# A change to a kernel

A Trainium2 kernel in raw Bass. Each change is traced through the code before it is run; then its result is given, and at the end why.

## The inputs

From the reference program:

~~~python
D_MODEL = 1024
BATCH = 1
SEQ = 1024
DEPTH = 1
CHUNK = 64
HEAD_DIM = 64
NORM_EPS = 1e-6
SB_HEADS = 4
SB_BLOCK = 128
SWA_HEADS = 4
SWA_KV_HEADS = 2
SWA_GROUP = SWA_HEADS // SWA_KV_HEADS
SWA_WINDOW = 128
SWA_WINDOW_CHUNKS = SWA_WINDOW // CHUNK
GLA_HEADS = 4
GLA_DK = 64
GLA_DV = 128
GLA_GATE_RANK = 16
GLA_GATE_TAU = 16.0
SB_W = SB_HEADS * HEAD_DIM
SWA_QW = SWA_HEADS * HEAD_DIM
SWA_KVW = SWA_KV_HEADS * HEAD_DIM
GLA_KW = GLA_HEADS * GLA_DK
GLA_VW = GLA_HEADS * GLA_DV
MIX_W = SB_W + SWA_QW + GLA_VW
IN_SPLITS = (SB_W, SB_W, SB_W, SWA_QW, SWA_KVW, SWA_KVW, GLA_KW, GLA_KW, GLA_VW, GLA_VW, GLA_GATE_RANK)
IN_W = sum(IN_SPLITS)
PEER_HEADS = 8
PEER_KEYS = 128
PEER_EXPERTS = PEER_KEYS * PEER_KEYS
PEER_DQ = 256
PEER_TOPK = 16
PEER_TOKEN_BLOCK = 128
kernel_name = "hybrid_sb_swa_gla_peer_trunk"
F32 = jnp.float32
_drawn_inputs = setup_inputs
def setup_inputs(seed: int = 0) -> dict:
    key = jax.random.key(seed)
    ks = jax.random.split(key, 20)
    n = jax.random.normal
    L, D = DEPTH, D_MODEL
    return {
        "x": n(ks[0], (BATCH, SEQ, D), F32),
        "c": n(ks[1], (BATCH, D), F32),
        "w_ada": n(ks[2], (L, D, 6 * D), F32) * (0.3 * D ** -0.5),
        "b_ada": n(ks[3], (L, 6 * D), F32) * 0.01,
        "g_norm_mix": 1.0 + 0.02 * n(ks[4], (L, D), F32),
        "w_in": n(ks[5], (L, D, IN_W), F32) * D ** -0.5,
        "g_q": 1.0 + 0.02 * n(ks[6], (L, HEAD_DIM), F32),
        "g_k": 1.0 + 0.02 * n(ks[7], (L, HEAD_DIM), F32),
        "sinks": 0.5 * n(ks[8], (L, SWA_HEADS), F32),
        "w_gla_a": n(ks[9], (L, GLA_GATE_RANK, GLA_KW), F32) * GLA_GATE_RANK ** -0.5,
        "b_gla_a": 0.01 * n(ks[10], (L, GLA_KW), F32),
        "g_mix_out": 1.0 + 0.02 * n(ks[11], (L, MIX_W), F32),
        "w_out": n(ks[12], (L, MIX_W, D), F32) * MIX_W ** -0.5,
        "g_norm_ffn": 1.0 + 0.02 * n(ks[13], (L, D), F32),
        "w_peer_q": n(ks[14], (L, D, PEER_HEADS * PEER_DQ), F32) * D ** -0.5,
        "peer_keys": n(ks[15], (L, 2, PEER_KEYS, PEER_DQ // 2), F32) * (PEER_DQ // 2) ** -0.5,
        "peer_u": n(ks[16], (L, PEER_EXPERTS, D), F32) * D ** -0.5,
        "peer_v": n(ks[17], (L, PEER_EXPERTS, D), F32),
    }
def setup_inputs(seed=0):
    import zlib
    import numpy as np
    out = dict(_drawn_inputs(seed))
    spreads = {}
    factors = {'b_ada': 3.414,
     'g_norm_mix': 6.988,
     'g_q': 8.0,
     'g_k': 8.0,
     'sinks': 8.0,
     'w_gla_a': 3.623,
     'b_gla_a': 64.0,
     'g_mix_out': 21.594,
     'g_norm_ffn': 26.198}
    for name, (base, spread) in spreads.items():
        noise = np.random.default_rng([zlib.crc32(name.encode()), seed]).standard_normal(out[name].shape)
        drawn = base * np.exp(spread * noise) if base else spread * noise
        out[name] = __import__('jax').numpy.asarray(drawn.astype(out[name].dtype))
    for name, factor in factors.items():
        out[name] = (out[name] * factor).astype(out[name].dtype)
    return out
~~~

## The kernel

This version passes the check below. Parts that the changes do not touch are left out, as marked.

~~~python
from contextlib import ExitStack
import numpy as np
import concourse.bass as bass
from concourse import mybir
F32 = mybir.dt.float32
F32R = mybir.dt.float32r
BF16 = mybir.dt.bfloat16
U32 = mybir.dt.uint32
ALU = mybir.AluOpType
ACT = mybir.ActivationFunctionType
AX = mybir.AxisListType
LINE = 512
P = 128
T = 1024
NT = T // P
D = 1024
KD = D // P
HALF = 512
EPS = 1e-6
HD = 64
H = 4
DV = 128
# ... lines 23 to 25 left out
TAU = 16.0
# ... lines 27 to 32 left out
TMW = 256
# ... lines 34 to 37 left out
NA = 4
NB_TILES = NT - NA
TA = NA * P
TBD = NB_TILES * P
# ... lines 42 to 44 left out
        self.eng, self.sem, self.n = eng, sem, 0
# ... lines 46 to 59 left out
def allocators(nc, ctx):
    def sb(name, shape, dt=F32):
        return ctx.enter_context(nc.sbuf_tensor(name, shape, dt, align_bytes=LINE if dt is F32R else 32))
    def ps(name, shape, dt=F32):
        return ctx.enter_context(nc.psum_tensor(name, shape, dt))
# ... lines 65 to 68 left out
class Norm:
    def __init__(self, nc, ctx, k, src, which, hi, lo, tag):
        sb, ps, sem = allocators(nc, ctx)
        self.nc, self.k, self.src, self.which, self.hi, self.lo = nc, k, src, which, hi, lo
# ... lines 73 to 80 left out
        self.turned = ps(tag + "turned", [P, 2, KD, P])
# ... lines 82 to 86 left out
    def columns(self, parts, n):
        per = NT // len(parts)
        return parts[n // per][:, :, n % per * P:(n % per + 1) * P]
    def load(self, sp, n):
        if n >= 4:
            sp.wait_ge(self.normed, n - 3)
        sp.dma_start(self.x[:, n % 4], self.src[n * P:(n + 1) * P, :]).then_inc(self.x_in[n % 4], 16)
    def deviation(self, act, n):
# ... lines 95 to 100 left out
        self.nc.scalar.activation(self.std[:, n:n + 1], self.ssq[:, n:n + 1], ACT.Sqrt, bias=self.eps[:, 0:1],
                                  scale=1.0 / D).then_inc(self.std_ready, 1)
    def split_high(self, act, n):
        act.wait_ge(self.full_ready, n + 1)
        self.nc.scalar.activation(self.columns(self.hi, n), self.full[:, n % 2], ACT.Copy).then_inc(self.hi_ready, 1)
# ... lines 106 to 125 left out
    def split_low(self, pool, n):
        pool.wait_ge(self.hi_ready, n + 1)
        self.nc.gpsimd.tensor_tensor(self.columns(self.lo, n), self.full[:, n % 2],
                                     self.columns(self.hi, n).bitcast(F32), ALU.subtract).then_inc(self.lo_ready, 1)
# ... lines 130 to 154 left out
def adaln_and_norm(nc, k, d, constants, hi, lo):
    with ExitStack() as ctx:
        sb, ps, sem = allocators(nc, ctx)
        norm = Norm(nc, ctx, k, d["x"], 0, (hi,), (lo,), "n1_")
        HJ = KD // 2
        BUF = 4
# ... lines 161 to 169 left out
        w_in = [sem(f"ada_w_in{b}") for b in range(BUF)]
        const_in, c_in, small_in, c_sig_ready, c_ready, row_ready, row_taken, vec = map(sem, (
# ... lines 172 to 253 left out
def project_in(nc, k, d, hi, lo, fm, tm, wide_row):
    with ExitStack() as ctx:
        sb, ps, sem = allocators(nc, ctx)
        raw = sb("w_in_raw", [P, 2, KD * TMW])
        whi = sb("w_in_hi", [P, 2, KD * TMW], F32R)
        wlo = sb("w_in_lo", [P, KD * TMW], F32R)
# ... lines 260 to 278 left out
        ada_used, row_ready, row_taken, vec, act_vec = map(sem, (
# ... lines 280 to 287 left out
        PAIRS = NTM // 2
# ... lines 289 to 325 left out
        with nc.Block(no_gpsimd_drain=True) as block:
# ... lines 327 to 352 left out
            def _(act):
# ... lines 354 to 357 left out
                def exponentials(g):
# ... lines 359 to 362 left out
                    nc.scalar.activation(decay[:, g].rearrange("p (t n) -> p t n", t=NT), ends, ACT.Exp,
                                         scale=1.0 / TAU).then_inc(e_ready, 1)
# ... lines 365 to 542 left out
def stick_breaking(nc, k, d, fm, tm, o, w_out, clear):
    HQ = NT // 2
    PAIRS = H // 2
    units = [(pair, half, j) for pair in range(PAIRS) for half in (1, 0) for j in range(HQ * half + HQ - 1, -1, -1)]
# ... lines 547 to 564 left out
    with ExitStack() as ctx:
        sb, ps, sem = allocators(nc, ctx)
# ... lines 567 to 583 left out
        with nc.Block(no_gpsimd_drain=True) as block:
# ... lines 585 to 720 left out
            def _(pool):
# ... lines 722 to 726 left out
                def scale(m, part):
# ... lines 728 to 767 left out
            def _(act):
# ... lines 769 to 778 left out
                for u in range(len(units)):
# ... lines 780 to 786 left out
                    if u == SQRT_AT:
                        act.wait_ge(eps_ready, 1)
                        act.wait_ge(summed, NT)
                        nc.scalar.activation(std[:, :, H:2 * H], ssq[:, :, H:2 * H], ACT.Sqrt, bias=eps[:, 0:1],
                                             scale=1.0 / HD)
                        nc.scalar.activation(std[:, :, 2 * H:], ssq[:, :, 2 * H:], ACT.Sqrt, bias=eps[:, 0:1],
                                             scale=1.0 / DV).then_inc(rooted, 1)
                        load_exp_and_ln(nc)
                act.wait_ge(head_summed, 2 * H - 1)
                nc.scalar.activation(std[:, :, 0:H], ssq[:, :, 0:H], ACT.Sqrt, bias=eps[:, 0:1],
                                     scale=1.0 / HD).then_inc(head_rooted, 1)
def sliding_window(nc, k, d, tm, o):
    W2 = 2 * P
    with ExitStack() as ctx:
        sb, ps, sem = allocators(nc, ctx)
# ... lines 802 to 814 left out
        raw = ps("sw_raw", [P, H, W2])
        turned = ps("sw_turned", [P, 2 * H, P])
# ... lines 817 to 941 left out
def gated_linear(nc, k, d, fm, tm, decays, o, clear):
    with ExitStack() as ctx:
        sb, ps, sem = allocators(nc, ctx)
# ... lines 945 to 961 left out
        gl_in, kend_ready, kt_ready, k_ready, upd_ready, state_ready, score_ready, att_ready, out_ready, out_taken, \
            zeroed, square_ready, ssq_ready, std_ready, rstd_ready, qk_steps = map(sem, (
# ... lines 964 to 968 left out
        with nc.Block() as block:
# ... lines 970 to 989 left out
            def _(pe):
# ... lines 991 to 1004 left out
                def scores(m):
# ... lines 1006 to 1012 left out
                    mm.then_inc(score_ready, 1)
# ... lines 1014 to 1042 left out
            def _(act):
                for g in range(2):
                    act.wait_ge(kt_ready, g + 1)
                    nc.scalar.activation(kend[:, :, g * P:(g + 1) * P], big[:, g].rearrange("p (t c) -> p t c", t=NT),
                                         ACT.Copy).then_inc(k_ready, 1)
                act.wait_ge(ssq_ready, NT)
                nc.scalar.activation(ssq[:], ssq[:], ACT.Sqrt, bias=eps[:, 0:1], scale=1.0 / HD).then_inc(std_ready, 1)
                for m in range(NT):
                    act.wait_ge(out_ready, m + 1)
                    nc.scalar.activation(o[:, m, 512:T].rearrange("p (g r c) -> p r g c", g=2, r=2), out, ACT.Copy).then_inc(out_taken, 1)
            @block.vector
            def _(dve):
# ... lines 1055 to 1079 left out
                for m in range(NT):
# ... lines 1081 to 1086 left out
                    dve.wait_ge(score_ready, m + 1)
# ... lines 1088 to 1091 left out
def split_in_place(nc, ctx, name, shape, side="left"):
    start = -(-nc.sbuf_base // LINE) * LINE
    raw = ctx.enter_context(nc.sbuf_tensor(name, shape, F32, side=side, align_bytes=LINE))
    low = nc.alloc_sbuf_tensor_at(name + "_low", shape, F32R, offset=nc.sbuf_top if side == "right" else start)
    return raw, low
# ... lines 1097 to 1100 left out
        sb, _, sem = allocators(nc, ctx)
# ... lines 1102 to 1113 left out
class OutWeights:
    def __init__(self, d, first, arrived):
        self.d, self.first, self.arrived = d, first, arrived
# ... lines 1117 to 1123 stand in the diff
        PIECES = 4
        KQ = KD // PIECES
        hi = sb("po_hi", [P, 2, KD, P], F32R)
# ... lines 1127 to 1139 stand in the diff
            = map(sem, ("po_turned_ready", "po_hi_ready", "po_lo_ready", "po_whi_ready", "po_wlo_ready", "po_y_ready",
                        "po_gated_ready", "po_x1_ready", "po_stored", "n2_ssq_ready", "n2_std_ready", "n2_rstd_ready",
                        "n2_normed", "n2_turned_ready", "n2_full_ready", "n2_hi_ready", "n2_lo_ready", "n2_eps_ready"))
        units = [(s, 2 * p + b) for p in range(NT // 2) for s in range(2) for b in range(2)]
        ends = [units.index((1, t)) for t in range(NT)]
        def rows(a, t):
            return a[t * P:(t + 1) * P, :]
        def columns(parts, t):
            return parts[t // NA][:, :, t % NA * P:(t % NA + 1) * P]
        def slot(t):
            return x[:, t % SLOTS]
        def blocks(t):
            return x[:, t % SLOTS].rearrange("p (k c) -> p k c", k=KD)
        with nc.Block(no_gpsimd_drain=True) as block:
            @block.sync
            def _(sp):
                w_out.load(sp, 1, raw[1])
                for t in range(NT):
# ... lines 1158 to 1164 stand in the diff
                    pool.wait_ge(x1_ready, ends[t] + 1)
                    pool.dma_start(rows(x1, t), o[:, t]).then_inc(stored, 16)
                def split_low(t):
                    pool.wait_ge(hi2_ready, t + 1)
# ... lines 1169 to 1178 stand in the diff
                def split_w(s, q):
# ... lines 1180 to 1186 stand in the diff
                        act.wait_ge(y_ready, ends[t - 2] + 1)
                    nc.scalar.activation(hi[:, t % 2], turned[:, t % 2], ACT.Copy).then_inc(hi_ready, 1)
                def deviation(t):
                    act.wait_ge(x1_ready, ends[t] + 1)
                    nc.scalar.activation(slot(t), o[:, t], ACT.Square, accum_out=ssq[:, t:t + 1]).then_inc(ssq_ready, 1)
                    act.wait_ge(ssq_ready, t + 1)
                    nc.scalar.activation(std[:, t:t + 1], ssq[:, t:t + 1], ACT.Sqrt, bias=eps[:, 0:1],
                                         scale=1.0 / D).then_inc(std_ready, 1)
                def modulated_high(t):
                    act.wait_ge(full_ready, t + 1)
                    nc.scalar.activation(columns(his, t), blocks(t), ACT.Copy).then_inc(hi2_ready, 1)
                split_w(0, 0)
                split_high(0)
                for q in range(1, PIECES):
                    split_w(0, q)
                split_high(1)
                for q in range(PIECES):
                    split_w(1, q)
                act.wait_ge(eps_ready, 1)
                for p in range(0, NT, 2):
# ... lines 1207 to 1212 stand in the diff
                        deviation(t)
                modulated_high(NT - 2)
                modulated_high(NT - 1)
            @block.vector
            def _(dve):
# ... lines 1218 to 1224 stand in the diff
                    if t >= 2:
                        dve.wait_ge(y_ready, ends[t - 2] + 1)
                    nc.vector.tensor_tensor(lo[:, t % 2], turned[:, t % 2], hi[:, t % 2].bitcast(F32),
                                            ALU.subtract).then_inc(lo_ready, 1)
                def residual(n):
                    s, t = units[n]
                    at = slice(s * HALF, (s + 1) * HALF)
                    dve.wait_ge(y_ready, n + 1)
                    nc.vector.tensor_tensor(o[:, t, at], y[:, n % 2], k.gate1[:, at], ALU.mult).then_inc(gated_ready, 1)
                    dve.wait_ge(gated_ready, n + 1)
                    dve.wait_ge(x_in[t % SLOTS], 16 * (t // SLOTS + 1))
                    nc.vector.tensor_tensor(o[:, t, at], o[:, t, at], x[:, t % SLOTS, at], ALU.add).then_inc(x1_ready, 1)
                def normalise(t):
                    dve.wait_ge(std_ready, t + 1)
                    nc.vector.reciprocal(rstd[:, t:t + 1], std[:, t:t + 1]).then_inc(rstd_ready, 1)
                    dve.wait_ge(rstd_ready, t + 1)
                    nc.vector.tensor_scalar(slot(t), o[:, t], rstd[:, t:t + 1], None, ALU.mult).then_inc(normed, 1)
# ... lines 1242 to 1248 stand in the diff
                split_w(0, 0)
                split_low(0)
                for q in range(1, PIECES):
                    split_w(0, q)
                split_low(1)
                for q in range(PIECES):
                    split_w(1, q)
                for p in range(0, NT, 2):
# ... lines 1257 to 1260 left out
                    for b in range(2):
                        residual(2 * p + 2 + b)
                        if p + b + 2 < NT:
                            split_low(p + b + 2)
# ... lines 1265 to 1270 stand in the diff
                    if t >= 2:
                        pe.wait_ge(lo_ready, t - 1)
                    for j in range(KD):
                        mm = nc.tensor.transpose(turned[:, t % 2, j], o[:, t, j * P:(j + 1) * P], k.ident[:])
# ... lines 1275 to 1284 stand in the diff
                for n, (s, t) in enumerate(units):
                    if s == 0:
                        pe.wait_ge(lo_ready, t + 1)
                    if n >= 2:
                        pe.wait_ge(gated_ready, n - 1)
# ... lines 1290 to 1296 stand in the diff
                    mm.then_inc(y_ready, 1)
                    if s == 0:
                        if t + 2 < NT:
                            turn(t + 2)
# ... lines 1301 to 1307 stand in the diff
    def __init__(self, nc, ctx, d, hi, lo, acts, tag, inputs):
        sb, ps, sem = allocators(nc, ctx)
        self.nc, self.src, self.hi, self.lo, self.acts = nc, d["peer_u"], hi, lo, acts
        self.u, self.uhi, self.ulo = inputs.u, inputs.uhi, inputs.ulo
        self.out = sb(tag + "act", [P, 2, TA])
        self.ps = ps(tag + "dots", [P, 2, TA])
# ... lines 1314 to 1317 left out
    def load(self, sp, n, c):
        src = self.src[n] if isinstance(n, int) else self.src[bass.ds(n, 1)].rearrange("a p k i -> (a p) k i")
        sp.dma_start(self.u[:, c], src).then_inc(self.u_in[c], 16)
    def load_first(self, sp):
        self.load(sp, 0, 0)
        self.load(sp, 1, 1)
    def load_and_store(self, sp, n, c, more):
        if more:
            sp.wait_ge(self.ulo_ready, n + 1)
            self.load(sp, n + 2, c)
# ... lines 1328 to 1333 left out
    def split_high(self, act, n, c, turn, first):
        act.wait_ge(self.u_in[c], 16 * turn + 16)
        if not first:
            act.wait_ge(self.dots_ready, n - 1)
        self.nc.scalar.activation(self.uhi[:, c], self.u[:, c], ACT.Copy).then_inc(self.uhi_ready, 1)
    def split_low(self, dve, n, c, first):
        dve.wait_ge(self.uhi_ready, n + 1)
        if not first:
            dve.wait_ge(self.dots_ready, n - 1)
        for kk in (slice(0, KD // 2), slice(KD // 2, KD)):
            last = self.nc.vector.scalar_tensor_tensor(self.ulo[:, c, kk], self.uhi[:, c, kk].bitcast(F32), -1.0,
                                                       self.u[:, c, kk], ALU.mult, ALU.add)
        last.then_inc(self.ulo_ready, 1)
# ... lines 1347 to 1350 left out
        for kk in range(KD):
# ... lines 1352 to 1355 left out
        for kk in range(KD):
# ... lines 1357 to 1359 left out
    def gelu(self, act, n, c, turn, first):
# ... lines 1361 to 1363 left out
        self.nc.scalar.activation(self.out[:, c], self.ps[:, c], ACT.Gelu).then_inc(self.gelu_ready, 1)
class ExpertInputs:
    def __init__(self, nc, ctx, d):
        sem = allocators(nc, ctx)[2]
        def sb(name, shape, dt=F32):
            return ctx.enter_context(nc.sbuf_tensor(name, shape, dt, side="right", align_bytes=LINE if dt is F32R else 32))
# ... lines 1370 to 1385 left out
    def high_u(self, act, c, turn):
        act.wait_ge(self.u_in[c], 16 * turn + 16)
        self.nc.scalar.activation(self.uhi[:, c], self.u[:, c], ACT.Copy).then_inc(self.uhi_ready, 1)
    def low_u(self, dve, n, c):
        dve.wait_ge(self.uhi_ready, n + 1)
        for kk in (slice(0, KD // 2), slice(KD // 2, KD)):
# ... lines 1392 to 1397 left out
class RouteInputs:
    def __init__(self, nc, ctx, d):
# ... lines 1400 to 1410 stand in the diff
    WIDE = ROWS * TOPK
    CAND = WIDE + (TOPK - ROWS) * SHORT
    assert all((a + 1) * (b + 1) > TOPK for a in range(ROWS, TOPK) for b in range(SHORT, TOPK))
    LOWEST = -3.0e38
# ... lines 1415 to 1420 stand in the diff
        dense_gate = sb("ro_dense_gate", [P, NB_TILES, P])
# ... lines 1422 to 1429 stand in the diff
        top = sb("ro_top", [P, 2, NT, TOPK])
        top_at = sb("ro_top_at", [P, 2, NT, TOPK], U32)
# ... lines 1432 to 1440 left out
        pick = sb("ro_pick", [P, NT, TOPK, TOPK], BF16)
        equal = sb("ro_equal", [P, PH * TOPK * TOPK])
# ... lines 1443 to 1452 stand in the diff
        gate_placed = [sem(f"ro_gate_placed{t}") for t in range(NB_TILES)]
        stream.stores = [(a, 16 * KEYS // 2) for a in ahead.stored]
        TAIL = range(PH * PER_HEAD, KEYS)
        with nc.Block(no_gpsimd_drain=True) as block:
            @block.sync
            def _(sp):
# ... lines 1459 to 1462 left out
                sp.wait_ge(lo_ready, 2)
                sp.dma_start(raw[:], d["w_peer_q"][1]).then_inc(w_in, 16)
                chunks(0)
                with sp.Fori(1, PH - 1) as h:
                    sp.wait_ge(lo_ready, 2 * h + 2)
                    sp.dma_start(raw[:], d["w_peer_q"][bass.ds(h + 1, 1)].rearrange("a p b k c -> (a p) b k c")).then_inc(w_in, 16)
# ... lines 1469 to 1479 left out
            def _(pool):
                elements = scratch[:].rearrange("a i t -> (a i t)").unsqueeze(1)
                places = dense_place[:].rearrange("p q t -> p (q t)")
                def split(h, p):
                    pool.wait_ge(hi_ready, 2 * h + p + 1)
                    nc.gpsimd.tensor_tensor(wlo[:, p], raw[:, p], whi[:, p].bitcast(F32),
                                            ALU.subtract).then_inc(lo_ready, 1)
                def place_gates(h):
# ... lines 1488 to 1491 left out
                    for q in range(TOPK * h, TOPK * h + TOPK):
                        for t in range(NB_TILES):
                            i = q * NB_TILES + t
                            nc.gpsimd.indirect_dma_start(
# ... lines 1496 to 1503 stand in the diff
                            split(h + 1, p)
                    if h:
# ... lines 1506 to 1508 left out
                    pool.wait_ge(gate_placed[t], 16 * P)
            @block.tensor
# ... lines 1511 to 1528 stand in the diff
                    pe.wait_ge(qT_ready, 2 * h + p + 1)
                    if not first or p:
                        pe.wait_ge(score_ready, 2 * h + p)
                    for t in range(NT):
                        mm = nc.tensor.matmul(s_ps[:, t], qT[:, p, t * P:(t + 1) * P], keys[:, p],
                                              start=True, stop=True)
                    mm.then_inc(s_ready, 1)
# ... lines 1536 to 1538 left out
                def head(h, first):
                    queries(h, 0, first)
                    if not first:
                        dots(h, 0, first)
                    queries(h, 1, first)
# ... lines 1544 to 1555 left out
            def _(act):
                def split(h, p):
                    act.wait_ge(w_in, 16 * h + 16)
                    nc.scalar.activation(whi[:, p], raw[:, p], ACT.Copy).then_inc(hi_ready, 1)
                def head(h, first, last):
                    def queries(p):
# ... lines 1562 to 1568 stand in the diff
                            act.wait_ge(score_used, h)
                        nc.scalar.activation(score[:, p], s_ps[:], ACT.Copy).then_inc(score_ready, 1)
                    def chunks(pair):
                        for c in range(2):
                            n, turn = PER_HEAD * h + 2 * pair + c, PER_HEAD // 2 * h + pair
                            ahead.gelu(act, n, c, turn, first and pair == 0)
                            ahead.split_high(act, n + 2, c, turn + 1, False)
                    for p in range(2):
                        queries(p)
                        if not last:
                            split(h + 1, p)
# ... lines 1580 to 1585 left out
                    scores(1)
                    for pair in range(0 if first else 2, PER_HEAD // 2):
                        chunks(pair)
# ... lines 1589 to 1596 stand in the diff
                with act.Fori(1, PH - 1) as h:
                    head(h, False, False)
                head(PH - 1, False, True)
                for n in TAIL:
                    ahead.gelu(act, n, n % 2, n // 2, False)
                    if n + 2 < KEYS:
                        ahead.split_high(act, n + 2, n % 2, n // 2 + 1, False)
# ... lines 1604 to 1608 left out
            def _(dve):
                def gates(h, link, low_half):
                    dve.wait_ge(exp_ready, h + 1)
# ... lines 1612 to 1614 left out
                    nc.vector.scalar_tensor_tensor(dense_expert[:, :, at], second_key[:, NA:, at], float(KEYS),
                                                   first_key[:, NA:, at], ALU.mult, ALU.add)
# ... lines 1617 to 1621 left out
                    if h == 0:
                        nc.vector.tensor_copy(dense_gate[:, :, at], gate[:, NA:, at]).then_inc(dense_ready, 1)
# ... lines 1624 to 1634 left out
                    nc.vector.tensor_tensor(dense_gate[:, :, at], gate[:, NA:, at], before[:], ALU.add).then_inc(dense_ready, 1)
                def head(h, first, final=False):
# ... lines 1637 to 1661 left out
                    dve.wait_ge(score_ready, 2 * h + 2)
# ... lines 1663 to 1665 left out
                    nc.vector.tensor_copy(top_key[:], top_at[:]).then_inc(score_used, 1)
# ... lines 1667 to 1679 left out
                    nc.vector.tensor_tensor(shifted[:], best[:], best[:, :, 0:1].to_broadcast([P, NT, TOPK]),
                                            ALU.subtract).then_inc(shifted_ready, 1)
# ... lines 1682 to 1697 left out
                def link(ins):
                    links[0] += 1
                    ins.then_inc(vec, 1)
                    dve.wait_ge(vec, links[0])
                    dve.nop(nofuse=True)
                dve.wait_ge(const_in, 32)
# ... lines 1704 to 1727 left out
def experts(nc, k, d, hi, lo, total, scratch, acts, sparse, x1, result, stream):
# ... lines 1729 to 1735 left out
    with ExitStack() as ctx:
        sb, ps, sem = allocators(nc, ctx)
# ... lines 1738 to 1741 left out
        whi = sb("ex_whi", [P, 2, 2, TBD], F32R)
        wlo = sb("ex_wlo", [P, 2, 2, TBD], F32R)
# ... lines 1744 to 1755 left out
        vhi_ready, vlo_ready, dots_ready, gelu_ready, weighted, whi_ready, wlo_ready, \
            y_ready, y_added, held_ready, pick_weighted, row_added, prod_ready = map(sem, (
# ... lines 1758 to 1772 left out
        with nc.Block(no_gpsimd_drain=True) as block:
# ... lines 1774 to 1871 left out
            def _(act):
# ... lines 1873 to 1875 left out
                def multiply(s, b, j, first):
# ... lines 1877 to 1881 left out
                    nc.scalar.activation(prod[:, h], ring[:, i, h * HALF:(h + 1) * HALF], ACT.Copy,
                                         scale=present[:, b, i:i + 1]).then_inc(prod_ready, 1)
                stream.high_u(act, 1, 0)
                stream.stores_done(act)
                def stage(s, b, first, last):
# ... lines 1887 to 1891 left out
                    for c in range(2):
# ... lines 1893 to 1906 left out
                        nc.scalar.activation(whi[:, b, c], dots[:, c], ACT.Copy).then_inc(whi_ready, 1)
# ... lines 1908 to 1912 left out
            def _(dve):
# ... lines 1914 to 1918 left out
                def add(s, n, first):
                    dst = total[:, NA + (HELD + n) // 2, n % 2 * HALF:(n % 2 + 1) * HALF]
                    dve.wait_ge(y_ready, ADDED * s + n + 1)
# ... lines 1922 to 1934 left out
                def low_weights(s, b, c):
                    dve.wait_ge(whi_ready, 2 * s + c + 1)
                    low_part(wlo[:, b, c], whi[:, b, c], dots[:, c]).then_inc(wlo_ready, 1)
# ... lines 1938 to 1941 left out
                def add_row(s, j, first):
# ... lines 1943 to 1947 left out
                    else:
                        dve.wait_ge(row_added, 2 * PER * s + j - 2 * NA + 1)
                        nc.vector.tensor_tensor(total[:, t, at], total[:, t, at], prod[:, h], ALU.add).then_inc(row_added, 1)
                stream.low_u(dve, 1, 1)
                def stage(s, b, first, last):
# ... lines 1953 to 1962 left out
                    for c in range(2):
                        n = 2 * s + c
                        if not first:
                            dve.wait_ge(y_ready, ADDED * s - ADDED)
# ... lines 1967 to 2014 left out
class Sparse:
    def __init__(self, nc, ctx):
        def sb(name, shape, dt=F32):
            return ctx.enter_context(nc.sbuf_tensor(name, shape, dt, side="right"))
# ... lines 2019 to 2022 left out
def trunk(nc, d, out):
    TAKEN.clear()
    x1 = nc.dram_tensor("x1_scratch", [T, D], F32)
    gates = nc.dram_tensor("gate_scratch", [KEYS, P, TBD], F32)
    acts = nc.dram_tensor("act_scratch", [KEYS, P, TA], F32)
    with ExitStack() as ctx:
        sb, ps, sem = allocators(nc, ctx)
        k = Kept()
        k.ident = sb("ident", [P, P])
        k.shift, k.scale = sb("shift", [P, 2, KD]), sb("scale", [P, 2, KD])
        k.gate2 = sb("gate2", [P, D])
        with ExitStack() as mix:
            def sbm(name, shape, dt=F32):
                return mix.enter_context(nc.sbuf_tensor(name, shape, dt, side="right"))
# ... lines 2037 to 2039 left out
            names = ("ident", "neg_tri", "neg_ones", "sb_far", "sb_near")
            with ExitStack() as parts:
                sbp = allocators(nc, parts)[0]
                k.neg_tri, k.neg_ones, k.sb_far, k.sb_near = (sbp(n, [P, P]) for n in names[1:])
                constants = tuple(zip((k.ident, k.neg_tri, k.neg_ones, k.sb_far, k.sb_near), names))
                with ExitStack() as normed:
                    hi, lo = (normed.enter_context(nc.sbuf_tensor(n, [P, KD, T], F32R, side="right", align_bytes=LINE))
                              for n in ("h_hi", "h_lo"))
                    adaln_and_norm(nc, k, d, constants, hi, lo)
                    fm = sbp("fm", [P, NFM, T])
                    tm = sbp("tm", [P, NT, NTM * TMW])
                    wide_row = sbp("wide_row", [P, T])
                    project_in(nc, k, d, hi, lo, fm, tm, wide_row)
# ... lines 2053 to 2056 left out
                w_out = OutWeights(d, split_in_place(nc, mix, "w_out_first", [P, KD, HALF], "right"), [sem(f"w_out_arrived{s}") for s in range(2)])
                sliding_window(nc, k, d, tm, o)
                stick_breaking(nc, k, d, fm, tm, o, w_out, clear)
            hi_b, lo_b = sb("h2_hi_b", [P, KD, TBD], F32R), sb("h2_lo_b", [P, KD, TBD], F32R)
            picks = ctx.enter_context(ExitStack())
            sbp = allocators(nc, picks)[0]
# ... lines 2063 to 2069 stand in the diff
        route(nc, k, d, (hi_a, hi_b), (lo_a, lo_b), sparse, acts, gates, first, stream)
        routing.close()
        picks.close()
        total = sb("total", [P, NT, D])
        experts(nc, k, d, hi_b, lo_b, total, gates, acts, sparse, x1, out, stream)
def _layout(inputs):
    def rep(a, shape):
        return np.ascontiguousarray(np.broadcast_to(a, shape))
    def col(a):
        return np.ascontiguousarray(np.asarray(a).reshape(-1, P).T)
    x = {n: np.asarray(a) for n, a in inputs.items()}
    order = np.array(SWA_ORDER)
    w_in = x["w_in"][0]
    cuts = np.cumsum([0, 256, 256, 256, 256, 128, 128, 256, 256, 512, 512, RANK])
    sb_q, sb_k, sb_v, sw_q, sw_k, sw_v, gl_q, gl_k, gl_v, gl_g, gl_r = (
        w_in[:, a:b] for a, b in zip(cuts[:-1], cuts[1:]))
    sw_q = sw_q.reshape(D, H, HD)[:, order].reshape(D, H * HD)
    def blocks(w, wide):
        return np.ascontiguousarray(w.reshape(KD, P, -1, wide).transpose(2, 1, 0, 3).reshape(-1, P, KD * wide))
# ... lines 2089 to 2096 left out
    return {
        "x": x["x"][0], "w_ada": x["w_ada"][0], "w_out": x["w_out"][0],
# ... lines 2099 to 2102 left out
        "w_in_fm": blocks(np.concatenate([sb_q, sb_k, gl_q, gl_k], 1), P),
        "w_in_lr": blocks(gl_r, RANK)[0],
# ... lines 2105 to 2133 left out
~~~

## The check

Each version is built for the chip and then run in the instruction-level simulator with its race detector on. The run must end, and the outputs must be finite and agree with the reference within bounds. A version can fail by a data race, a semaphore race, a deadlock, NaN or inf, wrong values, a read of memory that it has not written, or a refusal by the build. The simulator fills memory that was never written with NaN and refuses most reads of bytes that still belong to an earlier tile. The race detector takes semaphore waits and drains, with what follows from them, as order. Queue order serves between TensorE's matmuls and transposes, except in the row-tile case below; on another engine it does not order a compute instruction's write after an earlier compute instruction's read, whatever the distance. It also counts as data races, when nothing orders them, two engines on one PSUM bank and 32-partition quadrant, reads included; two matmuls from different row tiles of one tiling mode into one bank and quadrant; and two Pool instructions in which different Q7 cores both read or both write the same 16 partitions, the cores being counted from each operand's start partition. A wait on an engine's compute instruction covers its earlier compute instructions. Most reads of SBUF or PSUM bytes last written under another tensor's name are refused, padding included.

## Change 1, to the kernel above

~~~diff
--- before.py
+++ after.py
@@ -1117,7 +1117,7 @@
     def load(self, sp, half, dst):
         sp.dma_start(dst[:], self.d["w_out"][:, half * HALF:(half + 1) * HALF]
                      .rearrange("(k p) n -> p k n", p=P)).then_inc(self.arrived[half], 16)
-def project_out_and_norm(nc, k, d, o, w_out, x1, his, los, load_ahead):
+def project_out_and_norm(nc, k, d, o, w_out, x1, his, los, queries):
     with ExitStack() as ctx:
         sb, ps, sem = allocators(nc, ctx)
         SLOTS = 3
@@ -1127,13 +1127,15 @@
         lo = sb("po_lo", [P, 2, KD, P], F32R)
         second, second_low = split_in_place(nc, ctx, "po_w_second", [P, KD, HALF])
         raw, wlo = (w_out.first[0], second), (w_out.first[1], second_low)
-        whi = sb("po_whi", [P, 2, KD, HALF], F32R)
+        whi = (queries.as_out_weights(), sb("po_whi", [P, KD, HALF], F32R))
         x = sb("po_x", [P, SLOTS, D])
         ssq, std, rstd = (sb("po_" + n, [P, NT]) for n in ("ssq", "std", "rstd"))
         eps = sb("po_eps", [P, 1])
         turned = ps("po_turned", [P, 2, KD, P])
         y = ps("po_y", [P, 2, HALF])
         turned2 = ps("po_turned2", [P, KD, P])
+        q_ps = turned[:].rearrange("p b k c -> p b (k c)")
+        normed_banks = [turned2[:]] * (NT - 1) + [y[:].rearrange("p s (k c) -> p (s k) c", c=P)]
         x_in = [sem(f"po_x_in{b}") for b in range(SLOTS)]
         turned_ready, hi_ready, lo_ready, whi_ready, wlo_ready, y_ready, gated_ready, x1_ready, stored, \
             ssq_ready, std_ready, rstd_ready, normed, turned2_ready, full_ready, hi2_ready, lo2_ready, eps_ready \
@@ -1158,7 +1160,7 @@
                     if t >= SLOTS:
                         sp.wait_ge(lo2_ready, t - SLOTS + 1)
                     sp.dma_start(slot(t), rows(d["x"], t)).then_inc(x_in[t % SLOTS], 16)
-                load_ahead(sp)
+                queries.load(sp)
             @block.gpsimd
             def _(pool):
                 def store(t):
@@ -1169,10 +1171,15 @@
                     nc.gpsimd.tensor_tensor(columns(los, t), blocks(t), columns(his, t).bitcast(F32),
                                             ALU.subtract).then_inc(lo2_ready, 1)
                 for p in range(0, NT, 2):
+                    if p == NT - 2:
+                        for i in range(2):
+                            queries.split_low(pool, i)
                     store(p)
                     store(p + 1)
                     split_low(p)
-                    split_low(p + 1)
+                    if p < NT - 2:
+                        split_low(p + 1)
+                pool.wait_ge(lo2_ready, NT - 1)
                 pool.wait_ge(stored, 16 * NT)
             @block.scalar
             def _(act):
@@ -1180,7 +1187,7 @@
                     if q == 0:
                         act.wait_ge(w_out.arrived[s], 16)
                     at = slice(q * KQ, (q + 1) * KQ)
-                    nc.scalar.activation(whi[:, s, at], raw[s][:, at], ACT.Copy).then_inc(whi_ready, 1)
+                    nc.scalar.activation(whi[s][:, at], raw[s][:, at], ACT.Copy).then_inc(whi_ready, 1)
                 def split_high(t):
                     act.wait_ge(turned_ready, t + 1)
                     if t >= 2:
@@ -1207,6 +1214,11 @@
                     if p:
                         modulated_high(p - 2)
                         modulated_high(p - 1)
+                    if p == NT - 2:
+                        act.wait_ge(y_ready, units.index((0, NT - 1)) + 1)
+                        act.wait_ge(queries.w_in, 16)
+                        for i in range(2):
+                            queries.split_high(act, i)
                     for t in (p, p + 1):
                         if t + 2 < NT:
                             split_high(t + 2)
@@ -1218,7 +1230,7 @@
                 def split_w(s, q):
                     dve.wait_ge(whi_ready, PIECES * s + q + 1)
                     at = slice(q * KQ, (q + 1) * KQ)
-                    nc.vector.tensor_tensor(wlo[s][:, at], raw[s][:, at], whi[:, s, at].bitcast(F32),
+                    nc.vector.tensor_tensor(wlo[s][:, at], raw[s][:, at], whi[s][:, at].bitcast(F32),
                                             ALU.subtract).then_inc(wlo_ready, 1)
                 def split_low(t):
                     dve.wait_ge(hi_ready, t + 1)
@@ -1242,7 +1254,7 @@
                 def modulate(t):
                     dve.wait_ge(turned2_ready, t + 1)
                     for j in range(KD):
-                        last = nc.vector.tensor_scalar(blocks(t)[:, j], turned2[:, j], k.scale[:, 1, j:j + 1],
+                        last = nc.vector.tensor_scalar(blocks(t)[:, j], normed_banks[t][:, j], k.scale[:, 1, j:j + 1],
                                                        k.shift[:, 1, j:j + 1], ALU.mult, ALU.add)
                     last.then_inc(full_ready, 1)
                 nc.vector.memset(eps[:], EPS).then_inc(eps_ready, 1)
@@ -1265,6 +1277,9 @@
                         normalise(p + b)
                 modulate(NT - 2)
                 modulate(NT - 1)
+                dve.wait_ge(hi2_ready, NT)
+                nc.vector.tensor_tensor(columns(los, NT - 1), blocks(NT - 1), columns(his, NT - 1).bitcast(F32),
+                                        ALU.subtract)
             @block.tensor
             def _(pe):
                 def turn(t):
@@ -1275,10 +1290,12 @@
                     mm.then_inc(turned_ready, 1)
                 def turn_normed(t):
                     pe.wait_ge(normed, t + 1)
-                    if t:
+                    if t == NT - 1:
+                        pe.wait_ge(gated_ready, 2 * NT)
+                    elif t:
                         pe.wait_ge(full_ready, t)
                     for j in range(KD):
-                        mm = nc.tensor.transpose(turned2[:, j], slot(t)[:, j * P:(j + 1) * P], k.ident[:])
+                        mm = nc.tensor.transpose(normed_banks[t][:, j], slot(t)[:, j * P:(j + 1) * P], k.ident[:])
                     mm.then_inc(turned2_ready, 1)
                 turn(0)
                 turn(1)
@@ -1290,7 +1307,7 @@
                     for kk in range(KD):
                         if t == 0 and kk % KQ == 0:
                             pe.wait_ge(wlo_ready, PIECES * s + kk // KQ + 1)
-                        for a, b in ((hi, whi[:, s]), (hi, wlo[s]), (lo, whi[:, s])):
+                        for a, b in ((hi, whi[s]), (hi, wlo[s]), (lo, whi[s])):
                             mm = nc.tensor.matmul(y[:, n % 2], a[:, t % 2, kk], b[:, kk],
                                                   start=kk == 0 and a is hi and b is not wlo[s],
                                                   stop=kk == KD - 1 and a is lo)
@@ -1301,7 +1318,13 @@
                         if t >= 2:
                             turn_normed(t - 2)
                 turn_normed(NT - 2)
+                pe.wait_ge(lo_ready, NT)
+                pe.wait_ge(lo2_ready, NA)
+                queries.high_products(pe, q_ps, 0, 0, (his[0], los[0]))
                 turn_normed(NT - 1)
+                queries.high_products(pe, q_ps, 1, 0, (his[0], los[0]))
+                for i in range(2):
+                    queries.low_products(pe, q_ps, i, 0, his[0])
 PER_HEAD = 12
 LEAD = 4
 class Ahead:
@@ -1400,11 +1423,35 @@
         sb, ps, sem = allocators(nc, ctx)
         self.d = d
         self.raw, self.keys, self.iota = sb("ro_raw", [P, 2, KD, P]), sb("ro_keys", [P, 2, KEYS]), sb("ro_iota", [P, TOPK])
-        self.w_in, self.const_in = nc.alloc_semaphore("ro_w_in"), nc.alloc_semaphore("ro_const_in")
+        self.split = sb("ro_w_split", [P, 2, 2, KD, P], F32R)
+        self.whi, self.wlo = self.split[:, 0], self.split[:, 1]
+        self.w_in, self.const_in, self.hi_ready, self.lo_ready = (
+            nc.alloc_semaphore(n) for n in ("ro_w_in", "ro_const_in", "ro_hi_ready", "ro_lo_ready"))
+        self.nc = nc
     def load(self, sp):
         sp.dma_start(self.raw[:], self.d["w_peer_q"][0]).then_inc(self.w_in, 16)
         sp.dma_start(self.keys[:], self.d["peer_keys_T"]).then_inc(self.const_in, 16)
         sp.dma_start(self.iota[:], self.d["iota_rep"][:, 0:TOPK]).then_inc(self.const_in, 16)
+    def as_out_weights(self):
+        return self.split[:].rearrange("p a b k c -> p (a b k c)").rearrange("p (k n) -> p k n", k=KD)
+    def split_high(self, act, p):
+        self.nc.scalar.activation(self.whi[:, p], self.raw[:, p], ACT.Copy).then_inc(self.hi_ready, 1)
+    def split_low(self, pool, p):
+        pool.wait_ge(self.hi_ready, p + 1)
+        self.nc.gpsimd.tensor_tensor(self.wlo[:, p], self.raw[:, p], self.whi[:, p].bitcast(F32),
+                                     ALU.subtract).then_inc(self.lo_ready, 1)
+    def high_products(self, pe, q_ps, p, s, b):
+        pe.wait_ge(self.hi_ready, p + 1)
+        for kk in range(KD):
+            for a in b:
+                self.nc.tensor.matmul(q_ps[:, p, s * HALF:(s + 1) * HALF], self.whi[:, p, kk], a[:, kk],
+                                      start=kk == 0 and a is b[0], stop=False)
+    def low_products(self, pe, q_ps, p, s, b):
+        pe.wait_ge(self.lo_ready, p + 1)
+        for kk in range(KD):
+            mm = self.nc.tensor.matmul(q_ps[:, p, s * HALF:(s + 1) * HALF], self.wlo[:, p, kk], b[:, kk],
+                                       start=False, stop=kk == KD - 1)
+        return mm
 def route(nc, k, d, hi, lo, sparse, acts, scratch, inputs, stream):
     ROWS = 3
     SHORT = 4
@@ -1415,6 +1462,7 @@
     with ExitStack() as ctx:
         sb, ps, sem = allocators(nc, ctx)
         first_key, second_key, gate = (sb(n, [P, NT, P]) for n in ("first_key", "second_key", "pick_gate"))
+        q_ps = ps("ro_q_ps", [P, 2, T])
         ahead = Ahead(nc, ctx, d, hi[0], lo[0], acts, "ra_", stream)
         expert = sb("ro_expert", [P, NA, P])
         dense_expert = sb("ro_dense_expert", [P, NB_TILES, P])
@@ -1422,8 +1470,7 @@
         before = sb("ro_before", [P, NB_TILES, TOPK])
         dense_place = sb("ro_dense_place", [P, P, NB_TILES], U32)
         raw, keys, iota, w_in, const_in = inputs.raw, inputs.keys, inputs.iota, inputs.w_in, inputs.const_in
-        whi = sb("ro_whi", [P, 2, KD, P], F32R)
-        wlo = sb("ro_wlo", [P, 2, KD, P], F32R)
+        whi, wlo, hi_ready, lo_ready = inputs.whi, inputs.wlo, inputs.hi_ready, inputs.lo_ready
         qT = sb("ro_qT", [P, 2, T])
         score = sb("ro_score", [P, 2, NT, KEYS])
         rest = sb("ro_rest", [P, NT, KEYS])
@@ -1443,10 +1490,9 @@
         shifted = sb("ro_shifted", [P, NT, TOPK])
         total = sb("ro_total", [P, NT])
         inverse = sb("ro_inverse", [P, NT])
-        q_ps = ps("ro_q_ps", [P, T])
         s_ps = ps("ro_s_ps", [P, NT, KEYS])
-        hi_ready, lo_ready, q_ready, qT_ready, s_ready, score_ready, score_used, shifted_ready, \
-            exp_ready, vec = map(sem, ("ro_hi_ready", "ro_lo_ready", "ro_q_ready", "ro_qT_ready",
+        q_ready, qT_ready, s_ready, score_ready, score_used, shifted_ready, \
+            exp_ready, vec = map(sem, ("ro_q_ready", "ro_qT_ready",
                                        "ro_s_ready", "ro_score_ready", "ro_score_used", "ro_shifted_ready",
                                        "ro_exp_ready", "ro_vec"))
         token_ready, expert_ready, dense_ready = map(sem, ("ro_token_ready", "ro_expert_ready", "ro_dense_ready"))
@@ -1496,8 +1542,6 @@
                                 elements, bass.IndirectOffsetOnAxis(ap=places[:, i:i + 1], axis=0),
                                 dense_gate[:, t, q:q + 1], None).then_inc(gate_placed[t], 16)
                 nc.gpsimd.iota(sparse.token[:], [[P, NA]], 0, 1, True).then_inc(token_ready, 1)
-                for p in range(2):
-                    split(0, p)
                 for h in range(PH):
                     if h + 1 < PH:
                         for p in range(2):
@@ -1511,18 +1555,21 @@
             def _(pe):
                 pe.wait_ge(const_in, 32)
                 def queries(h, p, first):
+                    if first:
+                        inputs.high_products(pe, q_ps, p, 1, (hi[1], lo[1]))
+                        inputs.low_products(pe, q_ps, p, 1, hi[1]).then_inc(q_ready, 1)
+                        return
                     pe.wait_ge(hi_ready, 2 * h + p + 1)
-                    if not first or p:
-                        pe.wait_ge(qT_ready, 2 * h + p)
+                    pe.wait_ge(qT_ready, 2 * h + p - 1)
                     for s in range(2):
                         for kk in range(KD):
                             for b in (hi, lo):
-                                nc.tensor.matmul(q_ps[:, s * HALF:(s + 1) * HALF], whi[:, p, kk], b[s][:, kk],
+                                nc.tensor.matmul(q_ps[:, p, s * HALF:(s + 1) * HALF], whi[:, p, kk], b[s][:, kk],
                                                  start=kk == 0 and b is hi, stop=False)
                     pe.wait_ge(lo_ready, 2 * h + p + 1)
                     for s in range(2):
                         for kk in range(KD):
-                            mm = nc.tensor.matmul(q_ps[:, s * HALF:(s + 1) * HALF], wlo[:, p, kk], hi[s][:, kk],
+                            mm = nc.tensor.matmul(q_ps[:, p, s * HALF:(s + 1) * HALF], wlo[:, p, kk], hi[s][:, kk],
                                                   start=False, stop=kk == KD - 1)
                     mm.then_inc(q_ready, 1)
                 def scores(h, p, first):
@@ -1562,7 +1609,7 @@
                         act.wait_ge(q_ready, 2 * h + p + 1)
                         if not first:
                             act.wait_ge(s_ready, 2 * h + p - 1)
-                        nc.scalar.activation(qT[:, p], q_ps[:], ACT.Copy).then_inc(qT_ready, 1)
+                        nc.scalar.activation(qT[:, p], q_ps[:, p], ACT.Copy).then_inc(qT_ready, 1)
                     def scores(p):
                         act.wait_ge(s_ready, 2 * h + p + 1)
                         if not first:
@@ -1589,8 +1636,6 @@
                 def exponents(h):
                     act.wait_ge(shifted_ready, h + 1)
                     nc.scalar.activation(shifted[:], shifted[:], ACT.Exp).then_inc(exp_ready, 1)
-                for p in range(2):
-                    split(0, p)
                 for c in range(2):
                     ahead.split_high(act, c, c, 0, True)
                 head(0, True, False)
@@ -2063,7 +2108,7 @@
             hi_a, lo_a = sbp("h2_hi_a", [P, KD, TA], F32R), sbp("h2_lo_a", [P, KD, TA], F32R)
             routing = picks.enter_context(ExitStack())
             first = RouteInputs(nc, routing, d)
-            project_out_and_norm(nc, k, d, o, w_out, x1, (hi_a, hi_b), (lo_a, lo_b), first.load)
+            project_out_and_norm(nc, k, d, o, w_out, x1, (hi_a, hi_b), (lo_a, lo_b), first)
         recycle(nc)
         sparse = Sparse(nc, ctx)
         stream = ExpertInputs(nc, ctx, d)
~~~

### Trace

1. Hunks in order.
- `project_out_and_norm` takes `queries`, the RouteInputs object.
- `whi` becomes a pair: `whi[0]` is a view of `ro_w_split` as [P, 8, 512], `whi[1]` a new `po_whi`.
- `q_ps` is a view of `po_turned` as [P, 2, 1024]; `normed_banks[7]` is a view of `po_y`.
- SP calls `queries.load`.
- Pool: `queries.split_low(0,1)` at p=6, `split_low(7)` dropped, a wait `lo2_ready >= 7` added.
- ACT `split_w` is re-indexed.
- ACT at p=6: waits on `y_ready` and `w_in`, then `queries.split_high(0,1)` into `ro_w_split`.
- DVE `split_w` and `modulate` are re-indexed; DVE writes the low part of tile 7.
- PE: `turn_normed(7)` writes `y`; head-0 products for s=0 go into `po_turned`.
- RouteInputs gains `split`, `hi_ready`, `lo_ready` and the product helpers.
- `route`: `ro_q_ps` is [P, 2, T], allocated first; `whi`, `wlo` and two semaphores come from `inputs`.
- `route`: `split(0, p)` is removed on Pool and ACT; head 0 computes only s=1; the `qT_ready` wait is lowered by one; `q_ps[:, p]` is indexed.
- `trunk` passes `first`.

2. Indices. `units`: n=4p'+2s+b, so n=12:(0,6), 13:(0,7), 14:(1,6), 15:(1,7). `ends[6]=14`, `ends[7]=15`. `split` holds 2·2·8·128=4096 elements, equal to 8·512; the view fits.

3. Does ACT overwrite `whi[0]` while it is still read? The last PE reader is unit 13. ACT waits `y_ready >= 14`, which covers it. DVE's `split_w(0,q)` reads are behind `wlo_ready`, which PE waited on at t=0, so the same wait covers them. Pool's write of `wlo[:, i]` follows `hi_ready >= i+1` and inherits that order. Writes and reads all use the name `ro_w_split`. No race here.

4. Is there a cycle at p=6? `queries.load` on SP follows the load of x tile 7, which waits `lo2_ready >= 5` (Pool `split_low(4)`, trip p=4). That needs `hi2_ready >= 5`, ACT's `modulated_high(4)`, issued in trip p=6 before the new waits. Pool reaches `split_low(4)` after `store(5)`, which needs `x1_ready >= 12`, independent of the new code. So `w_in` reaches 16. Pool's `split_low(5)` needs `modulated_high(5)`, also ahead of the waits. `y_ready >= 14` needs unit 13: `lo_ready >= 8` and `gated_ready >= 12`; ACT's `split_high(7)` was issued in trip p=4. PE's `turn_normed(4)` after unit 12 needs `normed >= 5` and `full_ready >= 4`, both from earlier trips. `modulated_high(5)` already needed `turn_normed(5)`, which follows unit 13. The new ACT block is therefore reachable, and Pool's `queries.split_low` follows it.

5. PE tail. `pe.wait_ge(lo_ready, NT)` covers DVE's last read of `turned[:, 1]`; ACT's reads precede it through `hi_ready`. `lo2_ready >= 4` covers `los[0]` tiles 0-3 and, through `hi2_ready`, `his[0]`. The output `q_ps[:, p, 0:512]` is one bank each: banks 0 and 2 of `po_turned`. `turn_normed(7)` waits `normed >= 8` and `gated_ready >= 16`, so DVE has finished reading `y`. The transposes fill both `y` banks, and `modulate(7)` reads them after `turned2_ready >= 8`, while PE writes other banks. The dropped `full_ready >= 7` wait guarded `turned2`, which tile 7 no longer uses. The tail is ordered.

6. DVE's last instruction reads `blocks(7)` and `his` after `hi2_ready >= 8`, which follows `full_ready >= 8` and so DVE's own write. Both inputs start at partition 0, and DVE writes F32R in `split_low` with the same operand form. `no_gpsimd_drain=True` names Pool as the only engine left undrained at the block's end; Pool gains `lo2_ready >= 7` after its last split. Pool's `wlo` writes are covered by PE's `lo_ready` waits. The body of `recycle` is left out.

7. Semaphores in `route`. `hi_ready` and `lo_ready` enter at 2, as `split(0, p)` would have left them; they are made with `alloc_semaphore`, like `w_in`, which crosses the same boundary. `sp.wait_ge(lo_ready, 2)` passes at once and `raw` readers have finished. ACT's `split(1, p)` rewrites `whi[:, p]` after `queries(p)` waited `q_ready >= p+1`. For h=1, p=0 PE waits `qT_ready >= 1`, the copy out of `q_ps[:, 0]` of head 0; for h=7, p=1 it waits 14, the copy of head 6, p=1. The counts match two slots.

8. PSUM space in `route`: `ro_q_ps` 8 KiB = 4 banks, `s_ps` 8·128·4 = 2 banks, `ra_dots` 2·512·4 = 2 banks; 8 in all, on the printed allocations. SBUF: `ro_w_split` adds 16 KiB during the projection while `po_whi` shrinks by 16 KiB; in `route` it replaces two 8 KiB tensors.

9. Who writes `ro_q_ps` before its first read? For h=0, p=0, `high_products(pe, q_ps, 0, 1, ...)` and `low_products` write `q_ps[:, 0, 512:1024]` only. ACT then waits `q_ready >= 1` and runs `activation(qT[:, p], q_ps[:, p], ACT.Copy)`, reading columns 0 to 1023. Columns 0-511 get their first write under `ro_q_ps` at h=1. The change counts on the earlier products: `po_turned` and `ro_q_ps` are each the first printed PSUM allocation of their function and both four banks, so the addresses plausibly coincide. The Trainium skill, "PSUM — Partial Sum Buffer", states that `first_mm` clears bits only within the bank of the output, so on the chip bank 0 would keep its sums. But those bytes were last written under the name `po_turned`, a tensor freed when its ExitStack closed. The check refuses most reads of bytes last written under another tensor's name. Should the addresses differ, the bytes belong to another earlier tensor or were never written, which is refused as well.

10. Does `split_in_place` show aliasing to be accepted? There `low` is written under its own name before PE reads it, so it does not cover a read without a write. No printed line writes or renames `ro_q_ps[:, p, 0:512]` ahead of the copy.

11. Weighing. Steps 3 to 8 close without a race, cycle or overflow, apart from the unseen `recycle` and block-end behaviour. Step 9 holds on every schedule: the first ACT copy in `route` reads 512 columns that carry `po_turned`'s data. The forecast is a refused read at head 0, p=0.

Verdict before the run: it reads memory that it has not written, or goes out of bounds (chance of passing: 10 in 100).

### Result

The version read memory that it had not written, or went out of bounds.

~~~text
RuntimeError: Attempt to read data for psum tensor ro_q_ps (id: 15) accessed memory that's potentially conflicting with
  - po_turned (line 64, 
~~~

## Trying a fix

Step 9 found this fault: the tensor read, `ro_q_ps` (id 15), covers head-0 sums written as `po_turned`, which the helper on line 64 allocates; the message is cut there. A repair needs one PSUM tensor under one name for both functions, held by `RouteInputs`.

~~~diff
--- before.py
+++ after.py
@@ -1132,8 +1132,8 @@
         ssq, std, rstd = (sb("po_" + n, [P, NT]) for n in ("ssq", "std", "rstd"))
         eps = sb("po_eps", [P, 1])
-        turned = ps("po_turned", [P, 2, KD, P])
+        turned = queries.q_ps[:].rearrange("p b (k c) -> p b k c", c=P)
         y = ps("po_y", [P, 2, HALF])
         turned2 = ps("po_turned2", [P, KD, P])
-        q_ps = turned[:].rearrange("p b k c -> p b (k c)")
+        q_ps = queries.q_ps
         normed_banks = [turned2[:]] * (NT - 1) + [y[:].rearrange("p s (k c) -> p (s k) c", c=P)]
         x_in = [sem(f"po_x_in{b}") for b in range(SLOTS)]
@@ -1424,4 +1424,5 @@
         self.d = d
         self.raw, self.keys, self.iota = sb("ro_raw", [P, 2, KD, P]), sb("ro_keys", [P, 2, KEYS]), sb("ro_iota", [P, TOPK])
+        self.q_ps = ps("ro_q_ps", [P, 2, T])
         self.split = sb("ro_w_split", [P, 2, 2, KD, P], F32R)
         self.whi, self.wlo = self.split[:, 0], self.split[:, 1]
@@ -1463,5 +1464,5 @@
         sb, ps, sem = allocators(nc, ctx)
         first_key, second_key, gate = (sb(n, [P, NT, P]) for n in ("first_key", "second_key", "pick_gate"))
-        q_ps = ps("ro_q_ps", [P, 2, T])
+        q_ps = inputs.q_ps
         ahead = Ahead(nc, ctx, d, hi[0], lo[0], acts, "ra_", stream)
         expert = sb("ro_expert", [P, NA, P])
~~~

Transposes, early products and the head-0 copy now name one live tensor, so its first 512 columns keep a valid writer. PSUM stays at four banks for it plus two and two others in either function. The stack outlives both calls. The remaining risk is a second fault, at the block boundary or in the unseen `recycle`, that the refused read hid; the printed waits show none. Chance of passing: 85 in 100.

The patched version passed the check.

The run confirms that one tensor under one name closes the refusal, and it shows no second fault behind it; the patched version was not run on a chip. If `po_turned` and `ro_q_ps` already had the same addresses, as the printed allocations suggest, the engines run the same instructions on the same bytes as before, and the patch only quiets the check. What it adds is a guarantee: the carried sums stay in a tensor allocated across both calls, and no longer depend on where two tensors land. It adds no wait and keeps the early products; the four banks merely stay reserved between the calls. The words "A repair needs one PSUM tensor" are too strict: computing both halves in `route` again would also give the read a writer of its own name, at the price of the early products.

## Why change 1 failed

The deciding rule is the check's own: most reads of bytes last written under another tensor's name are refused, and this copy's read is one of them. The earlier kernel was safe because `for s in range(2)` wrote both halves under `ro_q_ps` before each copy.

Likely only the checker objects when the two four-bank tensors coincide exactly: the Trainium skill, "PSUM — Partial Sum Buffer", states that `first_mm` clears bits, not data, and only in the output's bank, so the sums would survive there. That coincidence was left to two separate allocations.

The trace in hindsight. Step 9 decided it, and holds. One phrase of step 11 is wrong: the refused copy is likely the first ACT copy out of `q_ps`, not the first ACT copy in `route`, since the two `ahead.split_high(act, c, c, 0, True)` copies are issued before `head(0, True, False)`. The message settles step 9's doubt in part: the two tensors overlap, though exact coincidence is not shown. Step 4 rested on left-out DVE loop lines for `normed` and `full_ready`, and step 6 on the unseen `recycle` and a guess about `no_gpsimd_drain`; step 8 counted printed allocations only. The patched version changes only where `ro_q_ps` is allocated and how it is viewed, so its pass settles those doubts for the simulator: no race, no cycle, and the 8 banks fit.

To carry over. When a change moves part of a computation into an earlier phase and leaves the result in PSUM for a later one, check that writer and reader use one tensor whose allocation spans both phases. List, for the first read, which columns were written under the name being read.
